# A change to a kernel

A Trainium2 kernel in raw Bass. Each change is traced through the code before it is run; then its result is given, and at the end why.

## The inputs

From the reference program:

~~~python
D_MODEL = 1024
BATCH = 1
SEQ = 512
DEPTH = 1
DEC_BATCH = 8
DEC_SEQ = 8
PAST_LEN = 1024
PAGE_SIZE = 128
POOL_WIDTH = D_MODEL // 2
POOL_WINDOWS = (2, 4, 8, 16)
POOL_GROUPS = len(POOL_WINDOWS)
POOL_GROUP_WIDTH = POOL_WIDTH // POOL_GROUPS
POOL_STATE = max(POOL_WINDOWS) - 1
HEAD_DIM = 64
N_HEADS = (D_MODEL - POOL_WIDTH) // HEAD_DIM
N_KV = 2
REP = N_HEADS // N_KV
NSA_WIDTH = N_HEADS * HEAD_DIM
KV_WIDTH = N_KV * HEAD_DIM
L_CMP = 32
STRIDE = 16
L_SEL = 64
TOP_N = 16
WINDOW = 512
N_BUCKETS = 32
MAX_DIST = 128
D_FF = ((8 * D_MODEL // 3 + 127) // 128) * 128
IN_WIDTH = POOL_WIDTH + NSA_WIDTH + 6 * KV_WIDTH + 3 * N_HEADS
ALPHA = (2.0 * DEPTH) ** 0.25
BETA = (8.0 * DEPTH) ** -0.25
Q_BLOCK = 64
LN_EPS = 1e-5
NEG = -1e30
kernel_name = "hymba_pool_nsa_macaron_decode_step"
~~~

The reference program's inputs, by name, type and shape:

~~~text
x_prompt: float32 [1, 512, 1024]
x_sample: float32 [8, 8, 1024]
c_prompt: float32 [1, 1024]
c_sample: float32 [8, 1024]
cache_k_cmp: float32 [1, 80, 128, 2, 64]
cache_v_cmp: float32 [1, 80, 128, 2, 64]
cache_k_slc: float32 [1, 80, 128, 2, 64]
cache_v_slc: float32 [1, 80, 128, 2, 64]
page_table: int32 [8, 8]
state_k_win: float32 [1, 8, 512, 2, 64]
state_v_win: float32 [1, 8, 512, 2, 64]
state_pool: float32 [1, 8, 15, 512]
w_ada: float32 [1, 1024, 9216]
b_ada: float32 [1, 9216]
ln_gain: float32 [1, 3, 1024]
ln_bias: float32 [1, 3, 1024]
w_ffn1_in: float32 [1, 1024, 5632]
w_ffn1_out: float32 [1, 2816, 1024]
w_ffn2_in: float32 [1, 1024, 5632]
w_ffn2_out: float32 [1, 2816, 1024]
w_in: float32 [1, 1024, 1816]
w_phi_k1: float32 [1, 2048, 64]
w_phi_k2: float32 [1, 64, 64]
w_phi_v1: float32 [1, 2048, 64]
w_phi_v2: float32 [1, 64, 64]
cmp_pos: float32 [1, 32, 64]
w_pool: float32 [1, 4, 128, 128]
pool_scale: float32 [1, 512]
w_out: float32 [1, 1024, 1024]
rel_bias: float32 [8, 32]
~~~

## The kernel

This version passes the check below. Parts that the changes do not touch are left out, as marked.

~~~python
from contextlib import ExitStack
import numpy as np
import concourse.bass as bass
from concourse import mybir
F32 = mybir.dt.float32
F32R = mybir.dt.float32r
I32 = mybir.dt.int32
ALU = mybir.AluOpType
ACT = mybir.ActivationFunctionType
AX = mybir.AxisListType
P = 128
D = 1024
KT = D // P
TP = 512
# ... lines 15 to 17 left out
T = TP + TS
HT = T // 2
# ... lines 20 to 23 left out
NH, NG, REP, DH = 8, 2, 4, 64
# ... lines 25 to 44 left out
OUTK = (8, 7, 7)
# ... lines 46 to 54 left out
PV_BADA, PV_G, PV_B, PV_PS = 0, 72, 96, 120
PV_N = 124
SHIFT = (0, 24, 48)
SCALE = (8, 32, 56)
# ... lines 59 to 67 left out
def build(nc, x_prompt, x_sample, c_prompt, c_sample, cache_k_cmp, cache_v_cmp, cache_k_slc, cache_v_slc,
# ... lines 69 to 73 left out
    ds = bass.ds
    with ExitStack() as ctx:
        def sb(name, shape, dt=F32, where=ctx):
            return where.enter_context(nc.sbuf_tensor(name, shape, dt))
        def sem(name):
            return ctx.enter_context(nc.semaphore(name))
# ... lines 80 to 84 left out
        ADA = sb("ADA", [P, 72, NC])
        PV = sb("PV", [P, PV_N])
        CT = sb("CT", [P, KT, 32])
        SEL = sb("SEL", [P, NC])
        IDN = sb("IDN", [P, P])
# ... lines 90 to 92 left out
        T2 = sb("T2", [P, 2, T])
# ... lines 94 to 97 left out
        MU = sb("MU", [P, T])
        RS = sb("RS", [P, T])
# ... lines 100 to 124 left out
        ps = ctx.enter_context(nc.psum_tensor("ps", [P, 8, 512], F32))
# ... lines 126 to 231 left out
        def product(pe, n, wslot, uslot, k0, nk, RH, RL, first, last, made=None, hook=None):
# ... lines 233 to 252 left out
        def split_args(ph, j, it=None, per=0):
# ... lines 254 to 383 left out
        def ln_act(act, i, mod):
# ... lines 385 to 389 left out
            for m in range(KT):
                act.wait_ge(normed, KT * i + m + 1)
                if mod is None:
                    nc.scalar.activation(XT[:, m, :], XT[:, m, :], ACT.Identity,
                                         bias=PV[:, PV_B + 8 * i + m:PV_B + 8 * i + m + 1],
                                         scale=PV[:, PV_G + 8 * i + m:PV_G + 8 * i + m + 1]).then_inc(ln_out, 1)
# ... lines 396 to 401 left out
                nc.scalar.activation(T2[:, m % 2, 0:TP], XT[:, m, 0:TP], ACT.Identity, bias=ADA[:, SHIFT[mod] + m, 0:1],
                                     scale=ADA[:, SCALE[mod] + m, 0:1]).then_inc(xn_read, 1)
                act.wait_ge(us_ready, KT * (mod - 1) + m + 1)
                act.wait_ge(xn_read, KT * (mod - 1) + m + 1)
                nc.scalar.activation(UH[:, m, :], T2[:, m % 2, :], ACT.Copy).then_inc(uh_done, 1)
        def ln_pool(pool, i, mod):
# ... lines 408 to 413 left out
            def modulated(m):
# ... lines 415 to 423 left out
                nc.gpsimd.tensor_tensor(us, us, sh, ALU.add).then_inc(us_ready, 1)
            if mod is not None:
                for m in range(KT):
                    modulated(m)
                for m in range(KT):
                    pool.wait_ge(xn_read, KT * (mod - 1) + m + 1)
                    nc.gpsimd.tensor_scalar(XT[:, m, :], XT[:, m, :], PV[:, PV_G + 8 * i + m:PV_G + 8 * i + m + 1],
                                            PV[:, PV_B + 8 * i + m:PV_B + 8 * i + m + 1], ALU.mult, ALU.add).then_inc(ln_out, 1)
        def residual(dve, m, s, gate, count):
# ... lines 433 to 439 left out
            nc.vector.tensor_tensor(buf[:, TP:T].rearrange("p (b t) -> p b t", b=NB),
                                    ps[:, 2 * s + 1, TP - HT:HT].rearrange("p (b t) -> p b t", b=NB),
                                    g[:, 0, 1:NC].unsqueeze(2).to_broadcast([P, NB, NI]),
                                    ALU.mult).then_inc(slot_free[s], 1)
# ... lines 444 to 448 left out
        def ffn_pe(pe, i):
# ... lines 450 to 470 left out
            def out_body(it, ada):
                for s in range(2):
                    pe.wait_ge(slot_free[s], SL0[b][s] + 1 + it)
                    k0 = 0
# ... lines 475 to 488 left out
            for s in range(2):
                pe.wait_ge(slot_free[s], SL0[b][s] + 1 + it)
                k0 = 0
# ... lines 492 to 527 left out
        def in_act(act, i, a, it, j, nxt):
# ... lines 529 to 533 left out
            if j % 2 == 0:
                act.wait_ge(chunk_mm, CH0[a] + it * 4 + (j + 3))
                nc.scalar.activation(tok2(MU[:, :]), psv(0), ACT.Silu).then_inc(slot_free[0], 1)
            else:
                act.wait_ge(slot_free[1], SL0[a][1] + 2 + it * 2 + j // 2)
                nc.scalar.activation(HH[:, ds(f, 1), :], T2[:, 0, :].unsqueeze(1), ACT.Copy).then_inc(hh_done, 1)
            if i == 1 and j == 3:
                ada_copy(act, it * 2 + (ADA_PRE + 1), 1, 1)
        def in_dve(dve, i, a, it, j, nxt):
# ... lines 543 to 545 left out
            if j % 2 == 1:
# ... lines 547 to 549 left out
                nc.vector.tensor_tensor(tok2(T2[:, 0, :]), tok2(MU[:, :]), psv(1), ALU.mult).then_inc(slot_free[1], 1)
                dve.wait_ge(hh_done, FT * (i - 1) + 1 + f)
                nc.vector.tensor_tensor(HL[:, ds(f, 1), :], T2[:, 0, :].unsqueeze(1),
                                        HH[:, ds(f, 1), :].bitcast(F32), ALU.subtract).then_inc(hl_done, 1)
        def ffn_dve(dve, i):
# ... lines 555 to 581 left out
            dve.sem_inc(stat_in, 1)
            it, q = KT // 2 - 1, 2 * i - 2
            for j in range(6):
# ... lines 585 to 591 left out
                elif j == 2:
# ... lines 593 to 595 left out
                    dve.sem_inc(stat_in, 1)
# ... lines 597 to 608 left out
        def ffn_sp(sp, i, w1, w2):
# ... lines 610 to 624 left out
            def out_body(it, ada):
                for j in range(6):
                    slot = (CH0[b] + j) % 2
                    c = j % 3
                    k0, nk = sum(OUTK[:c]), OUTK[c]
# ... lines 630 to 641 left out
        def ada_load(sp, n, half):
            sp.wait_ge(ada_mm, n * 2 + (half + 1))
            sp.dma_start(AW[:, half, :].rearrange("p (k n) -> p k n", k=4),
                         wav[:, 4 * half:4 * half + 4, ds(n * ACOL, ACOL)]).then_inc(ada_full[half], 16)
        def ada_part(pe, n, odd, half, pre=None):
# ... lines 647 to 654 left out
            for k in range(4):
                mm = nc.tensor.matmul(ps[32 * k:32 * k + 32, 6 + odd, 0:ACOL], CT[:, 4 * half + k, :],
                                      src[:, k * ACOL:(k + 1) * ACOL], start=(half == 0), stop=(half == 1),
                                      tile_position=(0, 32 * k))
            mm.then_inc(ada_mm, 1)
        def ada_add(pe, n, odd, bank, col, src=T2[:, 1, 0:2 * ACOL]):
# ... lines 661 to 665 left out
        def ada_copy(act, n, odd, late, dst=T2[:, 1, 0:2 * ACOL]):
            act.wait_ge(ada_mm, n * 2 + 4)
            act.wait_ge(ada_sum, n + 1 + late)
            nc.scalar.activation(dst[:, odd * ACOL:(odd + 1) * ACOL], ps[:, 6 + odd, 0:ACOL], ACT.Copy).then_inc(ada_s, 1)
# ... lines 670 to 691 left out
        def ada_evac_out(dve):
            dve.wait_ge(ada_sum, 2 + ADA_PRE + 1 + ADA_IN + ADA_OUT)
            ada_evac(2 * (ADA_PRE + ADA_IN), 5, 0, 2 * ADA_OUT)
            nc.vector.tensor_scalar(ADA[:, SCALE[2]:SCALE[2] + 8, :], ADA[:, SCALE[2]:SCALE[2] + 8, :], 1.0, None, ALU.add)
            nc.vector.tensor_scalar(ADA[:, GATE[2]:GATE[2] + 8, :], ADA[:, GATE[2]:GATE[2] + 8, :], 0.5, None, ALU.mult)
            nc.vector.drain()
# ... lines 698 to 704 stand in the diff
        NAT = v1["NAT"].rearrange("p (t n) -> p t n", t=5)
        NATP = v1["PX"][:, 0:1024].rearrange("p (t n) -> p t n", t=2)
        MKC, MVC, MKS, MVS, MKW, MVW, MG = 8, 9, 10, 11, 12, 13, 14
# ... lines 708 to 721 left out
        def attn_sp(sp):
# ... lines 723 to 772 left out
            sp.dma_start(WPL[:, :, :], w_pool[0].rearrange("g p n -> p g n")).then_inc(wpl_in, 16)
# ... lines 774 to 778 left out
            for b in range(2):
                sp.dma_start(AWF[64 * b:64 * b + 64, 0:PAST + NI],
                             bass.AP(BTD.tensor, EOFF - 7, [[BTW, NH], [1, NI], [1, PAST + NI]])).then_inc(sb_in, 16)
                sp.dma_start(AWF[64 * b:64 * b + 64, 1032:1032 + WIN + NI],
                             bass.AP(BWD.tensor, EOFF - 7, [[BWW, NH], [1, NI], [1, WIN + NI]])).then_inc(sb_in, 16)
# ... lines 784 to 794 left out
            with sp.Fori(0, 4) as it:
                sp.wait_ge(sk_t, it * 6 + 6)
                for b in range(2):
# ... lines 798 to 800 left out
                    sp.dma_start(KWN[:, b], state_k_win[0, ds(it * 2 + b, 1)].rearrange("a (j p) g d -> p (a j) (g d)", p=P)).then_inc(kwn_full, 16)
# ... lines 802 to 804 left out
        def attn_pool(pool):
# ... lines 806 to 816 left out
            nc.gpsimd.memset(VCP[:, :], 0.0).then_inc(phi_zero, 1)
            nc.gpsimd.memset(v1["QB"][:, :], 0.0)
            for c in range(3):
                pool.dma_start(GD[c].rearrange("b h i -> h b i"),
                               QT[NH * c:NH * c + NH, MG, TP:T].rearrange("h (b i) -> h b i", b=NB)).then_inc(gd_out, 16)
# ... lines 822 to 826 left out
            for k, (dp, dsm) in enumerate(((p_kc, s_kc), (p_vc, s_vc), (p_ks, s_ks), (p_vs, s_vs), (p_kw, s_kw), (p_vw, s_vw))):
# ... lines 828 to 831 left out
                pool.dma_start(dp[0, 0].rearrange("(t p) g d -> p t (g d)", p=P), NAT[:, 0:4, c:c + P]).then_inc(kv_out, 16)
                row = dsm[0] if k < 4 else dsm[0, :, WIN - NI:WIN]
                pool.dma_start(row.rearrange("b t g d -> b t (g d)"), NAT[0:TS, 4, c:c + P]).then_inc(kv_out, 16)
# ... lines 835 to 851 left out
            for g, w in enumerate(POOLW):
# ... lines 853 to 866 left out
                nc.gpsimd.tensor_scalar(nxt[:, 16 + w - 1:528], cur[:, 16 + w - 1:528], 1.0 / w, 0.0, ALU.mult, ALU.add)
                nc.gpsimd.tensor_tensor(nxt[:, 16:16 + w - 1], cur[:, 16:16 + w - 1], RCN[:, 0:w - 1], ALU.mult)
                nc.gpsimd.tensor_scalar(ns_[:, :, PST:23], cs_[:, :, PST:23], 1.0 / w, 0.0, ALU.mult, ALU.add)
                pool.drain()
# ... lines 871 to 886 stand in the diff
                nc.gpsimd.tensor_copy(QBS.rearrange("p (b n) -> p b n", b=2), QB[:, ds(it * 2, 2), :])
                nc.gpsimd.tensor_copy(KCSS[:, 0:2 * CS], KCS[:, ds(it * (2 * CS), 2 * CS)])
                nc.gpsimd.tensor_copy(KTS[:, :, PAST:PAST + NI], QT[:, MKS, ds(it * 16 + TP, 16)].rearrange("p (b i) -> p b i", b=2))
                nc.gpsimd.tensor_copy(KTW[:, :, WIN:WIN + NI],
                                      QT[:, MKW, ds(it * 16 + TP, 16)].rearrange("p (b i) -> p b i", b=2)).then_inc(sq_copy, 1)
                pool.wait_ge(sav_done, it + 1)
                for b in range(2):
                    pool.dma_start(VWN[:, b], state_v_win[0, ds(it * 2 + b, 1)].rearrange("a (j p) g d -> p (a j) (g d)", p=P)).then_inc(vwn_full, 16)
                    for j in range(NPG):
                        page = pool.value_load(IX[0:1, ds(it * 16 + (b * NPG + j), 1)], min_val=0, max_val=79)
                        pool.dma_start(VSN[:, b, j, :], cache_v_slc[0, ds(page, 1)].rearrange("a p g d -> (a p) (g d)")).then_inc(vsn_full, 16)
                nc.gpsimd.tensor_copy(VCSS[0:CS], VCN[0:CS, ds(it * 2, 2), :])
                nc.gpsimd.tensor_copy(VNWS[0:NI], VNW[0:NI, ds(it * 2, 2)]).then_inc(sv_copy, 1)
# ... lines 900 to 913 left out
        def nat_act(act, k0, k1):
            for k in range(k0, k1, 2):
# ... lines 916 to 918 left out
                nc.scalar.activation(dst[0:n], ps[0:n, k % 4, 0:len(tiles) * P], ACT.Copy).then_inc(nat_a, 1)
# ... lines 920 to 925 left out
        def attn_pe(pe):
# ... lines 927 to 945 left out
            nc.tensor.transpose(ps[:, 5, 0:LP], POSN[0:LP, :], IDN[0:LP, 0:LP]).then_inc(pos_t, 1)
# ... lines 947 to 978 left out
            pe.wait_ge(cp_ready, 1)
            for h in range(NH):
                mm = nc.tensor.transpose(ps[:, 2 + h // 4, (h % 4) * P:(h % 4 + 1) * P],
                                         v1["PCX"][:, h * P:(h + 1) * P], IDN[:, :])
                if h % 4 == 3:
# ... lines 984 to 1039 stand in the diff
                    pe.wait_ge(pm_done, g - 1)
                for h in range(2):
                    mm = nc.tensor.matmul(ps[:, 4 + 2 * (g % 2) + h, 0:HT], WPL[:, g, :], QT[:, g, h * HT:(h + 1) * HT],
# ... lines 1043 to 1050 stand in the diff
                for k in range(6):
                    pe.wait_ge(sk_a, it * 6 + (k + 1))
                    for j in range(4):
                        src = KSN[:, k // 2, 4 * (k % 2) + j, :] if k < 4 else KWN[:, k - 4, j, :]
                        mm = nc.tensor.transpose(ps[:, 4 + k % 2, j * P:(j + 1) * P], src, IDN[:, :])
                    mm.then_inc(sk_t, 1)
            def pair_pe(it, last):
# ... lines 1058 to 1074 left out
                nc.tensor.transpose(ps[:, 6, 0:P], SX[:, XC0:XC0 + P], IDN[:, :]).then_inc(sct, 1)
# ... lines 1076 to 1119 left out
                nc.tensor.transpose(ps[:, 6, 256:384], OW[:, :], IDN[:, :]).then_inc(so_t, 1)
# ... lines 1121 to 1133 left out
        def attn_act(act):
            a = "w_in"
            def evac(m, s, scale, n):
                act.wait_ge(chunk_mm, n + 3)
                dst = QT[:, ds(m, 1), :].rearrange("p a (h t) -> p (a h) t", h=2)
                nc.scalar.activation(dst, psv(s), ACT.Copy, scale=scale).then_inc(slot_free[s], 1)
# ... lines 1140 to 1151 left out
            nc.scalar.activation(tok2(QT[0:24, MG, :]), ps[0:24, 0:2, 0:HT], ACT.Sigmoid).then_inc(slot_free[0], 1)
            act.drain()
            act.sem_inc(win_done, 15)
# ... lines 1155 to 1157 left out
            nc.scalar.activation(GN.rearrange("p c h t -> p (c h) t"),
                                 ps[:, 4, 0:P].rearrange("p (t n) -> p n t", t=4)[:, 0:24, :], ACT.Copy).then_inc(gn_ready, 1)
            act.wait_ge(spn_t, 1)
            nc.scalar.activation(EXS.rearrange("p g b t -> p (g b t)"), ps[:, 6, 0:480], ACT.Copy).then_inc(exs_ready, 1)
# ... lines 1162 to 1166 left out
            nc.scalar.activation(G[:, 0:4, :], GS[:, 0:4, ::-1], ACT.Copy).then_inc(rev_done, 1)
# ... lines 1168 to 1177 left out
            nc.scalar.activation(PCX[:, :, :, :].rearrange("p h t c -> p (h t c)"),
                                 PCX[:, :, :, :].rearrange("p h t c -> p (h t c)"), ACT.Exp).then_inc(ct2_ready, 1)
            act.wait_ge(sb_in, 64)
            nc.scalar.activation(SBI[:, :], AWF[:, 0:PAST + NI][:, ::-1], ACT.Copy)
            nc.scalar.activation(WBI[:, :], AWF[:, 1032:1032 + WIN + NI][:, ::-1], ACT.Copy).then_inc(rev_done, 1)
            act.wait_ge(ix_in, 16)
# ... lines 1184 to 1205 stand in the diff
                nc.scalar.activation(tok2(QT[:, g, :]), ps[:, b:b + 2, 0:HT], ACT.Copy,
                                     scale=PV[:, PV_PS + g:PV_PS + g + 1]).then_inc(pm_done, 1)
            def keys(it):
                act.wait_ge(ss_mm, it + 1)
                for k in range(6):
                    act.wait_ge(sk_t, it * 6 + (k + 7))
                    dst = KTS[:, k // 2, 512 * (k % 2):512 * (k % 2) + 512] if k < 4 else KTW[:, k - 4, 0:512]
                    nc.scalar.activation(dst, ps[:, 4 + k % 2, :], ACT.Copy).then_inc(sk_a, 1)
            def pair_act(it, load, last):
                act.wait_ge(scx, it + 1)
                nc.scalar.activation(SX[:, XC0:XC0 + CS], SX[:, XC0:XC0 + CS], ACT.Exp, bias=NMC, scale=-1.0,
                                     accum_out=SSUM[:, 0:1]).then_inc(scp, 1)
                act.wait_ge(sct, it + 1)
                act.wait_ge(sav_done, it + 1)
                nc.scalar.activation(SPC[0:CS, :], ps[0:CS, 6, 0:P], ACT.Copy).then_inc(spc_ev, 1)
                act.wait_ge(sx_win, it + 1)
                nc.scalar.activation(SX[:, XW0:XC0], SX[:, XW0:XC0], ACT.Exp, bias=NMW, scale=-1.0,
                                     accum_out=SSUM[:, 2:3]).then_inc(sp_win, 1)
                act.wait_ge(sp_t, it * 4 + 1)
                nc.scalar.activation(SPT[:, 0:512], ps[:, 4, :], ACT.Copy).then_inc(sp_a, 1)
# ... lines 1226 to 1228 left out
                nc.scalar.activation(SX[:, 0:PAST + NI], SX[:, 0:PAST + NI], ACT.Exp, bias=NMS, scale=-1.0,
                                     accum_out=SSUM[:, 1:2]).then_inc(sp_slc, 1)
                act.wait_ge(sp_t, it * 4 + 3)
                nc.scalar.activation(SPT[:, 1024:1536], ps[:, 4, :], ACT.Copy).then_inc(sp_a, 1)
# ... lines 1233 to 1235 left out
                for g in range(2):
                    so = nc.scalar.activation(QT[64 * g:64 * g + 64, 4:8, ds(it * 16 + TP, 16)].rearrange("p r (b i) -> p r b i", b=2),
                                              ps[0:64, 6, 256:384].rearrange("p (b g r i) -> p g r b i", b=2, g=2, r=4)[:, g],
                                              ACT.Copy)
                so.then_inc(so_a, 1)
            keys(0)
            key_pages_act(act, 1)
            with act.Fori(0, 2) as it:
                pair_act(it, True, False)
# ... lines 1245 to 1251 stand in the diff
                nc.scalar.activation(UH[:, m, :], QT[:, m, :], ACT.Copy).then_inc(uh_done, 1)
            for j in range(8):
                if j == KT - 1:
# ... lines 1255 to 1258 left out
        def attn_dve(dve):
# ... lines 1260 to 1286 left out
                nc.vector.tensor_tensor(v1["PCX"][:, g * 512:g * 512 + 512], ps[:, g, :], v1["CB"][:, g * 512:g * 512 + 512], ALU.add)
            nc.vector.drain()
            nc.vector.tensor_reduce(NM8[:, :, :], PCX[:, :, :, :], AX.X, ALU.min)
            nc.vector.drain()
            nc.vector.tensor_tensor(PCX[:, :, :, :], NM8[:, :, :].unsqueeze(3).to_broadcast([P, NH, 4, 32]), PCX[:, :, :, :],
                                    ALU.subtract).then_inc(cx_ready, 1)
            dve.wait_ge(ct2_ready, 1)
            nc.vector.tensor_reduce(SUMC[:, :, :], PCX[:, :, :, :], AX.X, ALU.add)
# ... lines 1295 to 1352 stand in the diff
            nc.vector.memset(OW[:, :], 0.0)
            nc.vector.memset(SX[:, XC0 + CS:XC0 + P], 0.0)
            dve.wait_ge(gr_in, 96)
            nc.vector.drain()
            with dve.Fori(0, 4) as it:
                dve.wait_ge(sc_mm, it + 1)
                nc.vector.tensor_tensor(SX[:, XC0:XC0 + CS], ps[:, 3, 16:16 + CS], SBI[:, 31:31 + STR * (CS - 1) + 1:STR], ALU.add)
                nc.vector.drain()
                nc.vector.tensor_reduce(NMC, SX[:, XC0:XC0 + CS], AX.X, ALU.min).then_inc(scx, 1)
# ... lines 1362 to 1367 left out
                nc.vector.scalar_tensor_tensor(out=cx, in0=cx, scalar=TINY, in1=cx, op0=ALU.is_ge, op1=ALU.mult).then_inc(spc_n, 1)
# ... lines 1369 to 1372 left out
                nc.vector.tensor_reduce(NMW, SX[:, XW0:XC0], AX.X, ALU.min).then_inc(sx_win, 1)
# ... lines 1374 to 1394 left out
                nc.vector.tensor_reduce(NMS, SX[:, 0:PAST + NI], AX.X, ALU.min).then_inc(sx_slc, 1)
# ... lines 1396 to 1412 left out
                nc.vector.tensor_tensor(OW[:, 0:DH], OW[:, 0:DH], SO[:, 2], ALU.add).then_inc(ow_ready, 1)
                nc.vector.drain()
            for m in range(KT):
                dve.wait_ge(uh_done, KT * 2 + m + 1)
                nc.vector.tensor_tensor(UL[:, m, :], QT[:, m, :], UH[:, m, :].bitcast(F32), ALU.subtract).then_inc(u_split, 1)
# ... lines 1418 to 1420 left out
            for j in range(8):
# ... lines 1422 to 1435 left out
                if j in (3, KT - 2):
                    nc.vector.drain()
                    dve.sem_inc(stat_in, 1)
# ... lines 1439 to 1450 left out
        KWN = v3["KWN"].rearrange("p (b j n) -> p b j n", b=2, j=4)
        VWN = v3["VWN"].rearrange("p (b j n) -> p b j n", b=2, j=4)
        KTS = v3["KTS"].rearrange("p (b t) -> p b t", b=2)
# ... lines 1454 to 1462 stand in the diff
        GR = v1["GR"][:, 0:12].rearrange("p (a c) -> p a c", a=4)
        QB = v1["QB"].rearrange("p (b n) -> p b n", b=NB)
        WPL = v1["WPL"].rearrange("p (g n) -> p g n", g=4)
        PX = v1["PX"]
        G = v1["G"].rearrange("p (h n) -> p h n", h=NH)
# ... lines 1468 to 1488 stand in the diff
        phi2_full = sem("phi2_full")
        pos_in = sem("pos_in")
        pos_t = sem("pos_t")
# ... lines 1492 to 1504 left out
        spn_in, spn_t, exs_ready = sem("spn_in"), sem("spn_t"), sem("exs_ready")
        pooled = sem("pooled")
        wpl_in = sem("wpl_in")
# ... lines 1508 to 1515 stand in the diff
        VSN = v5["VSN"].rearrange("p (b j n) -> p b j n", b=2, j=NPG)
        VCSS = v5["VCSS"].rearrange("p (b n) -> p b n", b=2)
        VNWS = v5["VNWS"].rearrange("p (b c n) -> p b c n", b=2, c=2)
        SO = v5["SO"].rearrange("p (c n) -> p c n", c=3)
        XW0, XC0 = PAST + NI, PAST + NI + WIN + NI
        SSUM, RSS, WS = RS[:, 0:3], RS[:, 3:6], RS[:, 6:9]
        NMC, NMS, NMW, MNI, JM, RC0 = (RS[:, 9 + k:10 + k] for k in range(6))
# ... lines 1523 to 1538 stand in the diff
        sk_t = sem("sk_t")
        sk_a = sem("sk_a")
        ss_mm = sem("ss_mm")
        sct, spc_ev, im1, im_ready, im2 = sem("sct"), sem("spc_ev"), sem("im1"), sem("im_ready"), sem("im2")
        sx_win, sx_slc = sem("sx_win"), sem("sx_slc")
        sp_slc, sp_win = sem("sp_slc"), sem("sp_win")
# ... lines 1545 to 1552 stand in the diff
                          (cache_k_cmp, cache_v_cmp)[kv][0, ds(page, 1)].rearrange("a (t q) g d -> (a t) (q g d)", q=2)
                          ).then_inc(full, 16)
        def prompt_conv(pe, kv):
            pe.wait_ge(pm_ready, 2 * kv + 2)
            for l in range(LP):
                for g in range(NG):
# ... lines 1559 to 1584 left out
        def prompt_blocks(eng, kv):
# ... lines 1586 to 1594 left out
            for g in range(NG):
                if kv:
                    nc.scalar.activation(PM[:, kv, g, :, CP], ps[:, 5, 0:LP], ACT.Copy).then_inc(pm_ready, 1)
                else:
                    nc.vector.tensor_copy(PM[:, kv, g, :, CP], ps[:, 5, 0:LP]).then_inc(pm_ready, 1)
        def compress_evac(eng, kv, q):
            for b in range(NB):
                eng.wait_ge(kt_t, 8 * kv + b + 1)
                if kv:
                    eng.wait_ge(conv_done, 1)
# ... lines 1605 to 1612 left out
        def key_page(eng, it, b, j):
            page = eng.value_load(IX[0:1, ds(it * 16 + (b * NPG + j), 1)], min_val=0, max_val=79)
            eng.dma_start(KSN[:, b, j, :], cache_k_slc[0, ds(page, 1)].rearrange("a p g d -> (a p) (g d)")).then_inc(ksn_full, 16)
# ... lines 1616 to 1619 left out
        def compress_gelu(act, kv):
# ... lines 1621 to 1627 left out
            nc.scalar.activation(HG[:, NB * CS:NB * CS + CP], ps[:, 6 + kv, 0:CP], ACT.Gelu_apprx_tanh,
                                 bias=BV[:, kv:kv + 1]).then_inc(hg_ready, 1)
        block = ctx.enter_context(nc.Block())
        @block.sync
        def _(sp):
# ... lines 1633 to 1642 left out
            sp.dma_start(TAB[0:NH, :], rel_bias).then_inc(tab_in, 16)
# ... lines 1644 to 1662 left out
        def _(pool):
# ... lines 1664 to 1699 left out
            for dst, top in ((BT, BTW - EOFF), (BW, WIN)):
                nc.gpsimd.tensor_copy(dst[0:NH, EOFF:EOFF + ex], TAB[0:NH, 0:ex])
                for b in range(ex, NBKT):
                    lo_, hi_ = runs[b], min(runs[b + 1], top)
                    last = nc.gpsimd.tensor_copy(dst[0:NH, EOFF + lo_:EOFF + hi_],
                                                 TAB[0:NH, b:b + 1].to_broadcast([NH, hi_ - lo_]))
            last.then_inc(bt_ready, 1)
# ... lines 1707 to 1714 stand in the diff
            ln_pool(pool, 2, None)
        @block.scalar
        def _(act):
            act.sem_inc(kt_a, 2)
            act.sem_inc(ada_s, 2)
            act.sem_inc(sk_a, 2)
            act.sem_inc(so_a, 1)
# ... lines 1722 to 1725 left out
            nc.scalar.activation(CT[:, :, 0:NC], ps[:, 6, 0:KT * NC].rearrange("p (k c) -> p k c", c=NC),
                                 ACT.Copy).then_inc(ct_ready, 1)
            def x_evac(f):
                act.wait_ge(x_t, f + 1)
                nc.scalar.activation(XT[:, f, 0:TP], ps[:, 0, :], ACT.Copy)
                nc.scalar.activation(XT[:, f, TP:T], ps[:, 1, 0:TS], ACT.Copy).then_inc(slot_free[0], 1)
# ... lines 1732 to 1758 left out
                y_evac(act, t, 1)
        @block.tensor
        def _(pe):
# ... lines 1762 to 1770 stand in the diff
            pe.wait_ge(consts, 1)
            pe.wait_ge(c_silu, 1)
            for k in range(KT):
                mm = nc.tensor.transpose(ps[:, 6, k * NC:(k + 1) * NC], CSL[0:NC, k * P:(k + 1) * P], IDN[0:NC, 0:NC])
            mm.then_inc(c_t, 1)
            pe.wait_ge(vec_in, 64)
            nc.tensor.transpose(ps[:, 4, 0:PV_N], PVN[0:PV_N, :], IDN[0:PV_N, 0:PV_N]).then_inc(pv_t, 1)
# ... lines 1778 to 1785 left out
            for f in range(KT):
# ... lines 1787 to 1796 left out
                nc.tensor.transpose(ps[:, 2 * s + 1, 0:TS], XN[0:TS, 4, f * P:(f + 1) * P],
                                    IDN[0:TS, 0:TS]).then_inc(x_t, 1)
# ... lines 1799 to 1837 left out
            mm.then_inc(y_t[1], 1)
        @block.vector
        def _(dve):
# ... lines 1841 to 1849 stand in the diff
            dve.sem_inc(slot_free[1], 1)
            dve.wait_ge(pv_t, 1)
            nc.vector.tensor_copy(PV[:, :], ps[:, 4, 0:PV_N])
            nc.vector.drain()
            def x_evac(f):
                dve.wait_ge(x_t, f + 1)
                nc.vector.tensor_copy(XT[:, f, 0:TP], ps[:, 2, :])
                nc.vector.tensor_copy(XT[:, f, TP:T], ps[:, 3, 0:TS]).then_inc(slot_free[1], 1)
# ... lines 1858 to 1909 left out
~~~

## The check

Each version is built for the chip and then run in the instruction-level simulator with its race detector on. The run must end, and the outputs must be finite and agree with the reference within bounds. A version can fail by a data race, a semaphore race, a deadlock, NaN or inf, wrong values, a read of memory that it has not written, or a refusal by the build. The simulator fills memory that was never written with NaN and refuses most reads of bytes that still belong to an earlier tile.

## Change 1, to the kernel above

~~~diff
--- before.py
+++ after.py
@@ -698,7 +698,7 @@
             ada_fold(2)
         S1 = [("QT", 15 * T), ("NAT", 5 * 768), ("VCN", NB * P), ("KCS", 512), ("KCP", 32), ("VCP", P),
               ("GN", 96), ("QB", 512), ("WPL", 512), ("PX", 1584),
-              ("G", 4096), ("CB", 1024), ("PCX", 1024), ("ONAT", 2048), ("GR", 16)]
+              ("G", 4096), ("CB", 1024), ("PCX", 1024), ("X2", 2048), ("GR", 16)]
         v1 = carve(AR1, AR1N, S1)
         oG = sum(n for _k, n in S1[:10])
         QT = v1["QT"].rearrange("p (m t) -> p m t", m=15)
@@ -871,16 +871,7 @@
                 nc.gpsimd.tensor_tensor(QT[:, g, 0:TP], nxt[:, 16:528], QT[:, g, 0:TP], ALU.subtract)
                 us = QT[:, g, TP:T].rearrange("p (b t) -> p b t", b=NB)
                 nc.gpsimd.tensor_tensor(us, ns_[:, :, PST:23], us, ALU.subtract).then_inc(pooled, 1)
-            with pool.Fori(0, REP) as it:
-                for g in range(NG):
-                    pool.wait_ge(comb[g], it + 2)
-                    o = ONAT[:, :, ds(it * P + g * DH, DH)]
-                    nc.gpsimd.tensor_tensor(o, o, TMPO[g][:, 0], ALU.add)
-                    pool.drain()
-                    nc.gpsimd.tensor_tensor(o, o, TMPO[g][:, 1], ALU.add).then_inc(added[g], 1)
-            pool.drain()
-            pool.sem_inc(on_done, 1)
-            pool.wait_ge(o_t, 4)
+            pool.wait_ge(av_done, 2 * NU)
             pool.wait_ge(vnw_in, 32)
             with pool.Fori(0, 4) as it:
                 pool.wait_ge(ss_mm, it + 1)
@@ -984,56 +975,57 @@
                     mm.then_inc(cpt, 1)
             pe.wait_ge(cpt_a, 1)
             pe.wait_ge(cpt_d, 1)
-            for h in range(NH):
-                for t in range(4):
-                    g, r = h // REP, h % REP
-                    o = r * P + g * DH
-                    mm = nc.tensor.matmul(ps[:, 4 + t, o:o + DH], PTC[32 * t:32 * t + 32, h, :],
-                                          VCP[32 * t:32 * t + 32, g * DH:(g + 1) * DH], start=True, stop=True,
-                                          tile_position=(32 * t, 0))
-            mm.then_inc(ocm, 1)
-            pe.wait_ge(on_init, 4)
-            with pe.Fori(0, REP) as it:
-                pe.wait_ge(qs_ready, it + 1)
-                def scores(i):
-                    g, t, br = item(i)
-                    pe.wait_ge(x_ready, it * 16 + (i + 1))
-                    n = (t + 1) * P
-                    nc.tensor.matmul(ps[:, i % 4, 0:n], QS[64 * g:64 * g + 64, t * P:(t + 1) * P],
+            def scores(u, br):
+                r, t = step(u)
+                n = (t + 1) * P
+                for g in range(NG):
+                    i = 2 * br + g
+                    if u:
+                        pe.wait_ge(x_ready, 4 * (u - 1) + i + 1)
+                    nc.tensor.matmul(ps[:, i, 0:n], QT[64 * g:64 * g + 64, 4 + r, t * P:(t + 1) * P],
                                      QT[64 * g:64 * g + 64, (MKS, MKW)[br], 0:n], start=True, stop=True).then_inc(s_mm, 1)
-                def turn(i):
-                    g, t, br = item(i)
-                    pe.wait_ge(p_ready, it * 16 + (i + 1))
+            def turn(u, br):
+                r, t = step(u)
+                if u or br:
+                    pt_wait(pe, *((u, 0) if br else (u - 1, 1)))
+                for g in range(NG):
+                    pe.wait_ge(pn_ready, 4 * u + 2 * br + g + 1)
                     for k in range(t + 1):
-                        mm = nc.tensor.transpose(ps[:, 4 + i % 2, k * P:(k + 1) * P], X[:, i % 4, k * P:(k + 1) * P], IDN[:, :])
-                    mm.then_inc(t_done, 1)
-                def values(i):
-                    g, t, br = item(i)
-                    pe.wait_ge((pt_a, pt_d)[i % 2], it * 8 + (i // 2 + 1))
-                    if i < 2:
-                        pe.wait_ge(comb[g], it + 1)
-                    o, c = (br * 4 + t) * DH, (MVS, MVW)[br] - MKC
-                    for k in range(t + 1):
-                        mm = nc.tensor.matmul(ps[:, 6 + g, o:o + DH], PT[:, i % 2, k * P:(k + 1) * P],
-                                              NAT[:, k, c * P + g * DH:c * P + (g + 1) * DH], start=(k == 0), stop=(k == t))
-                    mm.then_inc(av_done, 1)
-                scores(0)
-                scores(1)
-                for u in range(0, 16, 2):
-                    for step, i in ((scores, u + 2), (values, u - 2), (turn, u)):
-                        if 0 <= i < 16:
-                            step(i)
-                            step(i + 1)
-                values(14)
-                values(15)
-            pe.wait_ge(on_done, 1)
-            for r in range(REP):
-                for t in range(4):
-                    mm = nc.tensor.transpose(ps[:, r, t * P:(t + 1) * P], ONAT[:, t, r * P:(r + 1) * P], IDN[:, :])
-                mm.then_inc(o_t, 1)
+                        mm = nc.tensor.transpose(ps[:, 4 + g, k * P:(k + 1) * P], X[xslot(u, 2 * br + g)][:, k * P:(k + 1) * P],
+                                                 IDN[:, :])
+                mm.then_inc(t_done, 1)
+            def values(u, br):
+                r, t = step(u)
+                pt_wait(pe, u, br)
+                out, c = ps[:, 6 + r % 2, t * P:(t + 1) * P], (MVS, MVW)[br] - MKC
+                if br == 0:
+                    if u % 4 == 0 and r >= 2:
+                        pe.wait_ge(o_a, r - 1)
+                    for g in range(NG):
+                        nc.tensor.matmul(out[64 * g:64 * g + 64], VCP[32 * t:32 * t + 32, g * DH:(g + 1) * DH],
+                                         PTC[32 * t:32 * t + 32, REP * g + r, :], start=True, stop=False,
+                                         tile_position=(32 * t, 64 * g))
+                for k in range(t + 1):
+                    for g in range(NG):
+                        mm = nc.tensor.matmul(out[64 * g:64 * g + 64], NAT[:, k, c * P + g * DH:c * P + (g + 1) * DH],
+                                              PT[br][:, g, k * P:(k + 1) * P], start=False, stop=(br == 1 and k == t))
+                mm.then_inc(av_done, 1)
+            scores(0, 0)
+            scores(0, 1)
+            for u in range(NU + 1):
+                if u:
+                    turn(u - 1, 0)
+                if u > 1:
+                    values(u - 2, 1)
+                if u:
+                    turn(u - 1, 1)
+                if u + 1 < NU:
+                    scores(u + 1, 0)
+                    scores(u + 1, 1)
+                if u:
+                    values(u - 1, 0)
+            values(NU - 1, 1)
             pe.wait_ge(wpl_in, 16)
-            pe.wait_ge(comb[0], 5)
-            pe.wait_ge(comb[1], 5)
             for g in range(4):
                 pe.wait_ge(pooled, g + 1)
                 if g >= 2:
@@ -1043,8 +1035,7 @@
                                           start=True, stop=True)
                 mm.then_inc(pm_mm, 1)
             pe.wait_ge(pm_done, 4)
-            pe.wait_ge(o_a, 2)
-            pe.wait_ge(o_d, 2)
+            pe.wait_ge(o_a, 4)
             def turn_keys(it):
                 pe.wait_ge(ksn_full, it * 256 + 256)
                 pe.wait_ge(kwn_full, it * 32 + 32)
@@ -1184,22 +1175,21 @@
             key_pages_act(act, 0)
             act.wait_ge(cpt, 1)
             nc.scalar.activation(PTC[:, 0:4, :].rearrange("p h n -> p (h n)"), ps[:, 2, :], ACT.Copy).then_inc(cpt_a, 1)
-            with act.Fori(0, REP) as it:
-                for i in range(16):
-                    g, t, br = item(i)
-                    n = (t + 1) * P
-                    act.wait_ge(x_ready, it * 16 + (i + 5))
-                    nc.scalar.activation(X[:, i % 4, 0:n], X[:, i % 4, 0:n], ACT.Exp, bias=NMX[:, i:i + 1], scale=-1.0,
-                                         accum_out=SUM[:, g, br, t:t + 1]).then_inc(p_ready, 1)
-                    if i % 2 == 1:
-                        k = i - 1
-                        nk = (item(k)[1] + 1) * P
-                        act.wait_ge(t_done, it * 16 + (k + 5))
-                        act.wait_ge(av_done, it * 16 + (k + 1))
-                        nc.scalar.activation(PT[:, 0, 0:nk], ps[:, 4, 0:nk], ACT.Copy).then_inc(pt_a, 1)
-            for r in range(2):
-                act.wait_ge(o_t, r + 1)
-                nc.scalar.activation(QT[:, 4 + r, 0:TP], ps[:, r, :], ACT.Copy).then_inc(o_a, 1)
+            for u in range(NU + 1):
+                if u:
+                    pt_evac(act, u - 1, 0)
+                if u < NU:
+                    r, t = step(u)
+                    for i in range(4):
+                        x, k = X[xslot(u, i)][:, 0:(t + 1) * P], xslot(u, i)
+                        act.wait_ge(x_ready, 4 * u + i + 1)
+                        nc.scalar.activation(x, x, ACT.Exp, bias=NMX[:, k:k + 1], scale=-1.0,
+                                             accum_out=SUM[:, k:k + 1]).then_inc(p_ready, 1)
+                if u:
+                    pt_evac(act, u - 1, 1)
+                if u % 4 == 1 and u > 1:
+                    o_evac(act, u // 4 - 1)
+            o_evac(act, REP - 1)
             for g in range(4):
                 act.wait_ge(pm_mm, g + 1)
                 b = 4 + 2 * (g % 2)
@@ -1245,7 +1235,6 @@
             pair_act(2, False, False)
             pair_act(3, False, True)
             act.wait_ge(so_a, 5)
-            act.wait_ge(o_d, 2)
             act.wait_ge(pm_done, 4)
             act.wait_ge(kv_out, 16 * KV_STORES)
             for m in range(KT):
@@ -1295,58 +1284,45 @@
             nc.vector.drain()
             nc.vector.reciprocal(WC[:, :, :], SUMC[:, :, :])
             nc.vector.scalar_tensor_tensor(out=v1["PCX"][:, :], in0=v1["CB"][:, :], scalar=BIG / 10, in1=v1["PCX"][:, :],
-                                           op0=ALU.is_lt, op1=ALU.mult).then_inc(cp_ready, 1)
+                                           op0=ALU.is_lt, op1=ALU.mult)
             nc.vector.drain()
             nc.vector.tensor_tensor(WC[:, :, :], WC[:, :, :], GN[:, 0], ALU.mult)
+            nc.vector.drain()
+            nc.vector.tensor_tensor(PCX[:, :, :, :], PCX[:, :, :, :], WC[:, :, :].unsqueeze(3).to_broadcast([P, NH, 4, 32]),
+                                    ALU.mult).then_inc(cp_ready, 1)
             dve.wait_ge(cpt, 2)
             nc.vector.tensor_copy(PTC[:, 4:8, :].rearrange("p h n -> p (h n)"), ps[:, 3, :]).then_inc(cpt_d, 1)
-            nc.vector.drain()
-            nc.vector.tensor_copy(QS, QT[:, 4, 0:TP]).then_inc(qs_ready, 1)
-            for t in range(4):
-                if t == 0:
-                    dve.wait_ge(ocm, 1)
-                nc.vector.tensor_tensor(ONAT[:, t, :].rearrange("p (r g n) -> p r g n", r=REP, g=NG),
-                                        ps[:, 4 + t, :].rearrange("p (r g n) -> p r g n", r=REP, g=NG),
-                                        WC[:, :, t].rearrange("p (g r) -> p r g", g=NG).unsqueeze(3).to_broadcast([P, REP, NG, DH]),
-                                        ALU.mult).then_inc(on_init, 1)
-            nc.vector.drain()
-            with dve.Fori(0, REP) as it:
-                def biased(i):
-                    g, t, br = item(i)
-                    n, s = (t + 1) * P, i % 4
-                    dve.wait_ge(s_mm, it * 16 + (i + 2))
-                    dve.wait_ge(t_done, it * 16 + (i + 1))
-                    nc.vector.tensor_tensor(X[:, s:s + 1, 0:n], ps[:, s:s + 1, 0:n],
-                                            G[:, ds(it + 4 * g, 1), (3 - t) * P:512], ALU.add)
-                    nc.vector.drain()
-                    nc.vector.tensor_reduce(NMX[:, i:i + 1], X[:, s, 0:n], AX.X, ALU.min).then_inc(x_ready, 1)
-                def evac(i):
-                    nk = (item(i)[1] + 1) * P
-                    dve.wait_ge(t_done, it * 16 + (i + 5))
-                    dve.wait_ge(av_done, it * 16 + (i + 1))
-                    nc.vector.tensor_copy(PT[:, 1, 0:nk], ps[:, 5, 0:nk]).then_inc(pt_d, 1)
-                for i in range(16):
-                    biased(i)
-                    if i >= 3 and i % 2 == 1:
-                        evac(i - 2)
-                nc.vector.tensor_copy(QS.unsqueeze(1), QT[:, ds(it + 5, 1), 0:TP]).then_inc(qs_ready, 1)
-                evac(15)
-                for g in range(NG):
-                    dve.wait_ge(av_done, it * 16 + (17 + g))
-                nc.vector.reciprocal(MU[:, 32:48], MU[:, 16:32])
-                nc.vector.drain()
-                for g in range(NG):
-                    nc.vector.tensor_tensor(WGT[:, g], WGT[:, g], GN[:, 1:3, ds(it + 4 * g, 1), :].rearrange("p c a t -> p c (a t)"),
-                                            ALU.mult)
-                nc.vector.drain()
-                dve.wait_ge(pooled, 4)
-                for g in range(NG):
-                    dve.wait_ge(added[g], it + 1)
-                    nc.vector.tensor_tensor(TMPO[g], ps[:, 6 + g, :].rearrange("p (c t n) -> p c t n", c=2, t=4),
-                                            WGT[:, g].unsqueeze(3).to_broadcast([P, 2, 4, DH]), ALU.mult).then_inc(comb[g], 1)
-            for r in range(2, 4):
-                dve.wait_ge(o_t, r + 1)
-                nc.vector.tensor_copy(QT[:, 4 + r, 0:TP], ps[:, r, :]).then_inc(o_d, 1)
+            def biased(u, i):
+                r, t = step(u)
+                n, k = (t + 1) * P, xslot(u, i)
+                dve.wait_ge(s_mm, 4 * u + i + 1)
+                if u >= 2:
+                    dve.wait_ge(t_done, 2 * (u - 2) + i // 2 + 1)
+                nc.vector.tensor_tensor_reduce(out=X[k][:, 0:n], in0=ps[:, i, 0:n], in1=G[:, r + REP * (i % 2), (3 - t) * P:512],
+                                               scale=1.0, scalar=TOP, op0=ALU.add, op1=ALU.min,
+                                               accum_out=NMX[:, k:k + 1]).then_inc(x_ready, 1)
+            def weighted(u):
+                r, t = step(u)
+                k0 = xslot(u, 0)
+                w = WGT[:, k0:k0 + 4]
+                dve.wait_ge(p_ready, 4 * (u + 1))
+                nc.vector.reciprocal(w, SUM[:, k0:k0 + 4])
+                nc.vector.drain()
+                w2 = w.rearrange("p (c g) -> p c g", c=2)
+                nc.vector.tensor_tensor(w2, w2, GN[:, 1:3, r:r + REP + 1:REP, t], ALU.mult)
+                nc.vector.drain()
+                for k in range(k0, k0 + 4):
+                    x = X[k][:, 0:(t + 1) * P]
+                    nc.vector.tensor_scalar(x, x, WGT[:, k:k + 1], None, ALU.mult).then_inc(pn_ready, 1)
+            for u in range(NU + 1):
+                if u:
+                    weighted(u - 1)
+                if u < NU:
+                    for i in range(4):
+                        biased(u, i)
+                if u:
+                    pt_evac(dve, u - 1, 1)
+            dve.wait_ge(av_done, 2 * NU)
             nc.vector.tensor_copy(BD[:, 0:64], SBI[:, 0:64])
             nc.vector.tensor_copy(BD[:, 960:PAST], SBI[:, 960:PAST])
             nc.vector.memset(RSS[:, 0:1], 1.0)
@@ -1454,9 +1430,6 @@
         KTW = v3["KTW"].rearrange("p (b t) -> p b t", b=2)
         base4 = PAST + NI + WIN + NI + 2 * PAST + 4 * WIN
         v4 = carve(AR2[:, base4:AR2N], AR2N - base4, [("X", 4 * 512), ("PT", 2 * 512)])
-        X = v4["X"].rearrange("p (s n) -> p s n", s=4)
-        PT = v4["PT"].rearrange("p (s n) -> p s n", s=2)
-        QS = T2[:, 1, 0:512]
         VCN = v1["VCN"].rearrange("p (b n) -> p b n", b=NB)
         KCS, KCP, VCP = v1["KCS"], v1["KCP"], v1["VCP"]
         GN = v1["GN"].rearrange("p (c h t) -> p c h t", c=3, h=NH)
@@ -1468,21 +1441,20 @@
         CB = v1["CB"].rearrange("p (h t c) -> p h t c", h=NH, t=4)
         PTC = v1["CB"].rearrange("p (h n) -> p h n", h=NH)
         PCX = v1["PCX"].rearrange("p (h t c) -> p h t c", h=NH, t=4)
-        ONAT = v1["ONAT"].rearrange("p (t n) -> p t n", t=4)
+        X = [v[:, q * 512:(q + 1) * 512] for v in (v4["X"], v1["X2"]) for q in range(4)]
+        PT = [v.rearrange("p (g n) -> p g n", g=NG) for v in (v4["PT"], v1["PCX"])]
+        NU, TOP = 4 * REP, 3.0e38
         SPN = T2[:, 1, 0:512]
         EXS = T2[:, 0, 0:480].rearrange("p (g b t) -> p g b t", g=4, b=NB)
         oGS = oG + NH * 512
         GS = AR1[:, oGS:oGS + NH * 512].rearrange("p (h n) -> p h n", h=NH)
         AWF = AW[:, :, :].rearrange("p s n -> p (s n)")
         VNW = AWF.rearrange("p (b c n) -> p b c n", b=NB, c=2)
-        NMX = MU[:, 0:16]
-        SUM = MU[:, 16:32].rearrange("p (g c t) -> p g c t", g=2, c=2)
-        WGT = MU[:, 32:48].rearrange("p (g c t) -> p g c t", g=2, c=2)
+        NMX, SUM, WGT = MU[:, 0:8], MU[:, 16:24], MU[:, 32:40]
         NM8 = MU[:, 48:80].rearrange("p (h t) -> p h t", h=NH)
         SUMC = MU[:, 80:112].rearrange("p (h t) -> p h t", h=NH)
         WC = MU[:, 112:144].rearrange("p (h t) -> p h t", h=NH)
         BV = MU[:, 144:146]
-        TMPO = [v.rearrange("p (c t n) -> p c t n", c=2, t=4) for v in (T2[:, 0, 0:512], RS[:, 0:512])]
         GD = nc.dram_tensor("gate_dram", [3, NB, NH, NI], F32, kind="Internal").ap()
         phi_zero = sem("phi_zero")
         phi_full = sem("phi_full")
@@ -1508,8 +1480,6 @@
         pm_mm, pm_done = sem("pm_mm"), sem("pm_done")
         cs_mm, cx_ready, cp_ready, ct2_ready = sem("cs_mm"), sem("cx_ready"), sem("cp_ready"), sem("ct2_ready")
         cpt, cpt_a, cpt_d = sem("cpt"), sem("cpt_a"), sem("cpt_d")
-        ocm = sem("ocm")
-        on_init = sem("on_init")
         v5 = carve(AR1[:, oG:AR1N], 8192, [("SX", PAST + NI + WIN + NI + P), ("SPT", 14 * P), ("BD", PAST), ("VSN", 2 * PAST), ("KCSS", P),
                                              ("VCSS", 2 * P), ("VNWS", 4 * P), ("QBS", P), ("SPC", P), ("SO", 192), ("OW", P)])
         SX, SPT, BD, KCSS, QBS, SPC, OW = (v5[k] for k in ("SX", "SPT", "BD", "KCSS", "QBS", "SPC", "OW"))
@@ -1523,16 +1493,14 @@
         EQ, DR, IM, IM2 = RS[:, 20:34], RS[:, 36:50], RS[:, 52:69], RS[:, 72:89]
         gd_out, gr_in, vnw_in = sem("gd_out"), sem("gr_in"), sem("vnw_in")
         qb_ready = sem("qb_ready")
-        qs_ready = sem("qs_ready")
+        pn_ready = sem("pn_ready")
         s_mm = sem("s_mm")
         x_ready = sem("x_ready")
         p_ready = sem("p_ready")
         t_done = sem("t_done")
         pt_a, pt_d = sem("pt_a"), sem("pt_d")
         av_done = sem("av_done")
-        comb = [sem("comb0"), sem("comb1")]
-        added = [sem("added0"), sem("added1")]
-        on_done, o_t, o_a, o_d = sem("on_done"), sem("o_t"), sem("o_a"), sem("o_d")
+        o_a = sem("o_a")
         ksn_full, kwn_full, vsn_full, vwn_full = sem("ksn_full"), sem("kwn_full"), sem("vsn_full"), sem("vwn_full")
         sq_copy, sv_copy = sem("sq_copy"), sem("sv_copy")
         sc_mm, scx, scp, spc_n = sem("sc_mm"), sem("scx"), sem("scp"), sem("spc_n")
@@ -1545,8 +1513,31 @@
         sp_t, sp_a, sp_d = sem("sp_t"), sem("sp_a"), sem("sp_d")
         sav_done, so_comb = sem("sav_done"), sem("so_comb")
         ow_ready, so_t, so_a = sem("ow_ready"), sem("so_t"), sem("so_a")
-        def item(i):
-            return i % 2, (3, 2, 0, 1)[i // 4], (i // 2) % 2
+        def step(u):
+            return u // 4, 3 - u % 4
+        def xslot(u, i):
+            return 4 * (u % 2) + i
+        def pt_on_act(u, br):
+            return br == 0 or step(u)[1] == 3
+        def pt_count(u, br):
+            pairs = [(v, c) for v in range(u + 1) for c in range(2) if (v, c) <= (u, br)]
+            return sum(pt_on_act(*p) == pt_on_act(u, br) for p in pairs)
+        def pt_wait(pe, u, br):
+            pe.wait_ge(pt_a if pt_on_act(u, br) else pt_d, pt_count(u, br))
+        def pt_evac(eng, u, br):
+            if pt_on_act(u, br) != (eng is nc.scalar):
+                return
+            n = (step(u)[1] + 1) * P
+            eng.wait_ge(t_done, 2 * u + br + 1)
+            if u:
+                eng.wait_ge(av_done, 2 * (u - 1) + br + 1)
+            if eng is nc.scalar:
+                nc.scalar.activation(PT[br][:, :, 0:n], ps[:, 4:6, 0:n], ACT.Copy).then_inc(pt_a, 1)
+            else:
+                nc.vector.tensor_copy(PT[br][:, :, 0:n], ps[:, 4:6, 0:n]).then_inc(pt_d, 1)
+        def o_evac(act, r):
+            act.wait_ge(av_done, 8 * (r + 1))
+            nc.scalar.activation(QT[:, 4 + r, 0:TP], ps[:, 6 + r % 2, :], ACT.Copy).then_inc(o_a, 1)
         def page_load(eng, kv, b, j, full):
             page = eng.value_load(IX[0:1, ds(b * NPG + j, 1)], min_val=0, max_val=79)
             eng.dma_start(PG[64 * (j % 2):64 * (j % 2) + 64, ds(b + NB * kv, 1), j // 2, :],
@@ -1707,8 +1698,6 @@
             pool.wait_ge(bt_ready, 1)
             pool.dma_start(BTD, BT[0:NH, :]).then_inc(bt_out, 16)
             pool.dma_start(BWD, BW[0:NH, :]).then_inc(bt_out, 16)
-            for g in range(2):
-                pool.sem_inc(added[g], 1)
             ln_pool(pool, 0, 1)
             attn_pool(pool)
             ln_pool(pool, 1, 2)
@@ -1762,9 +1751,6 @@
             pe.sem_inc(chunk_mm, 2)
             pe.sem_inc(ada_mm, 2)
             pe.sem_inc(ada_sum, 2)
-            pe.sem_inc(s_mm, 1)
-            pe.sem_inc(t_done, 4)
-            pe.sem_inc(av_done, 2)
             pe.sem_inc(sk_t, 6)
             pe.sem_inc(ss_mm, 1)
             pe.sem_inc(sav_done, 1)
@@ -1841,9 +1827,6 @@
             dve.sem_inc(split_done, 2)
             dve.sem_inc(hl_done, 1)
             dve.sem_inc(kt_d, 2)
-            dve.sem_inc(x_ready, 4)
-            dve.sem_inc(comb[0], 1)
-            dve.sem_inc(comb[1], 1)
             dve.sem_inc(sx_slc, 1)
             dve.sem_inc(so_comb, 1)
             dve.sem_inc(slot_free[0], 1)
~~~

### Trace

1. The hunks, in order.
- Carve: `ONAT` becomes `X2`, 2048 columns both ways.
- Pool: the loop that adds `TMPO` goes, with `on_done` and `o_t`; `pool.wait_ge(av_done, 2 * NU)` stands in.
- PE: scores go to banks 0-3, transposes to 4-5, and accumulation (compressed, selected and window branches) to bank `6 + r % 2`. The `comb` waits before the pooling matmuls go; `o_a` 4 replaces `o_a`/`o_d` 2 after them.
- ACT: an unrolled loop of Exp, `pt_evac` and `o_evac`; the `o_d` wait goes.
- DVE: weights are folded into PCX before `cp_ready`; `biased`, `weighted` and `pt_evac` are unrolled. The waits on `pooled`, `added` and `ocm` go.
- Views: eight X slots, two PT buffers (`v4["PT"]` and `v1["PCX"]`), NMX/SUM/WGT of 8 columns. `QS` and `TMPO` go.
- Semaphores: `pn_ready` is new and several go, with their initial increments.

2. Space. `X2` has `ONAT`'s width, so no carve grows. Offsets from oG: G 0-4096, CB 4096-5120, PCX 5120-6144, X2 6144-8192. GS starts at 4096 with 8 x 512 columns, so it covers CB, PCX and X2. Is GS read after X2 is written? CB and PCX hold scores before the new loop starts, and X2 is first written by DVE at `biased(1, 0)`, the engine that also wrote ONAT first. The reader of GS[:, 4:8] is left out, so this stays undecided and carries no weight.

3. Compressed branch. `PCX * WC` follows two drains, and `cp_ready` now sits on that multiply. PE waits `cp_ready` 1, then transposes each head to [32t+c, q]. `PTC[32 * t:32 * t + 32, REP * g + r, :]` as moving operand with VCP [32, 64] gives [64, 128], the shape of `out[64 * g:64 * g + 64]`. PTC overwrites CB after `cpt`, which follows the last read of CB. The shapes agree.

4. Is an accumulation group broken by another's `start=True`? PE order is values(0,0), values(0,1), values(1,0), and so on: at trip u, `values(u - 2, 1)` precedes `values(u - 1, 0)`. The Trainium skill's PSUM page says a first matmul clears bits for the whole bank on the quadrants written. Groups g=0 (partitions 0-63) and g=1 (64-127) use different quadrants, and each column group of one g closes before the next opens. Data of earlier columns is kept, as only bits are cleared. No fault.

5. Does the chain of waits cycle? First trips: PE scores(0) raises `s_mm` to 4. DVE biased(0) raises `x_ready` to 4, ACT Exp raises `p_ready` to 4, and PE scores(1) waits `x_ready` 1..4. DVE weighted(0) waits `p_ready` 4 and raises `pn_ready` to 4. PE turn(0,0) gives `t_done` 1; ACT `pt_evac(0, 0)` waits 1 and gives `pt_a` 1; turn(0,1) waits `pt_a` 1. Step 0 has t = 3, so branch 1 is also on ACT: `pt_a` 2. At u=1 branch 1 is on DVE, `pt_d` 1, after biased(2), whose scores PE issued at trip 1.
Middle: `o_evac(0)` at u=5 waits `av_done` 8, reached by values(3,1), which PE runs at trip 5 before turn(4,1). values(8,0) waits `o_a` 1. Last: `av_done` ends at 32 = 2 * NU. No cycle.

6. Are the X slots and columns reused safely? Slot set u % 2. biased(2, i) waits `t_done` 1 + i // 2, after the transposes that read those slots; NMX was read by Exp earlier in the same chain. SUM for u+2 is written after `x_ready`, which DVE raises after weighted(u). PT[0] rewrite waits `av_done` 2(u-1)+1, which is values(u-1,0). PT[1] lies on PCX, whose last reader is the PE transpose ahead of `t_done` 2. Scores banks 0-3 wait `x_ready`, after DVE read them. These close.

7. Overlay by v5. VSN, KCSS, QBS and the rest lie on PTC, PT[1] and X2. Pool waits `av_done` 32, the last PE read of PT[1] and later than every X access, since Exp precedes `pn_ready`, which precedes the transposes. SX and BD on G are written by DVE after `av_done` 32. Closed.

8. Removed `dve.wait_ge(pooled, 4)`. TMPO used T2[:, 0], where EXS lives, and RS. DVE now writes `RSS` with only `av_done` behind it. Whether pooling touches RS depends on left-out lines; it cannot be settled.

9. Banks 6 and 7 after the loop. Readers: `nc.scalar.activation(QT[:, 4 + r, 0:TP], ps[:, 6 + r % 2, :], ...)`. r=2 reads bank 6, at u=13 on ACT. r=3 reads bank 7, after the loop, behind `act.wait_ge(av_done, 32)`.
Next writer: PE, after `values(NU - 1, 1)` raises `av_done` to 32, runs the pooling matmuls `ps[:, 4 + 2 * (g % 2) + h, 0:HT]`. g=0 writes banks 4 and 5, whose last evacuations were waited for through `pt_wait(pe, 15, ...)`. g=1 writes banks 6 and 7.
What holds g=1 back? Its waits are `wpl_in` 16 (a DMA), `pooled` 2 (Pool), and `if g >= 2` for `pm_done`, which does not apply.

10. Does one of those waits imply that `o_evac(3)` is done? `pooled` comes from Pool work placed before Pool's `av_done` wait, with nothing from ACT's last evacuation behind it. `wpl_in` is a DMA load. The latest ACT signal that PE has seen is `pt_a` for step (15, 0); (15, 1) has t = 0, so it is on DVE. In ACT's program `o_evac(2)` at u=13 comes before that `pt_a`, so bank 6 is covered. `o_evac(3)` comes after it, so bank 7 is not. `pe.wait_ge(o_a, 4)` stands after all four pooling groups and after `pm_done` 4, too late. Inside the loop PE waits only up to `o_a` 2 (r = 3).
So the g=1, h=1 matmul writes bank 7, columns 0:288, on all partitions, while ACT may still read bank 7, columns 0:512. The removed `pe.wait_ge(comb[0], 5)` and `pe.wait_ge(comb[1], 5)` held exactly this place: those incremented after DVE read banks 6 and 7.

11. Could timing hide it? The two g=0 matmuls lie between, and ACT may well finish first, but that is duration, not an order. The Trainium skill's PSUM page says two engines on one bank and quadrant must be kept apart by a semaphore, and that the hardware does not arbitrate. A race detector that follows semaphores sees a PE write and an ACT read with no edge between them.

12. Operands elsewhere: `tensor_tensor_reduce` on DVE takes one PSUM input and one SBUF input, and ACT and DVE evacuations read PSUM into SBUF; GpSimd touches no PSUM.

13. Weighing. The RS and GS questions hang on unseen lines. The missing edge between `o_evac(3)` and the second pooling matmul pair is on every schedule, entirely in printed lines. The build and the loop before it look sound, so the forecast is a data race on PSUM bank 7.

Verdict before the run: it fails with a data race (chance of passing: 7 in 100).

### Result

The version failed with a data race.

~~~text
PsumBankConflict: PSUM bank conflict (core 0): Activation READ(ps) and the earlier PE WRITE(ps) both use PSUM bank 7, partitions 0-31, and nothing orders them: the earlier instruction is PE instruction #5121 and engine Activation is only synchronized with PE instructions through #5117.
Prior Instruction I-6931 :  PE Matmult out=[dt.float32@ps_set+3584:[[4096, 128], [1, 288]]] in=[dt.float32@AR1_set+864:[[25344, 128], [1, 288]], dt.float32@AR1_set+14912:[[25344, 128], [1, 128]]] start_tensor_calc=True stop_tensor_calc=True tile_size=(128, 128) tile_position=(0, 0)  update:S[pm_mm]++1
Current Instruction I-3617 : ACT Activation wait:S[av_done]>=32 out=[dt.float32@AR1_set+4032:[[25344, 128], [1, 512]]] in=[dt.float32@ps_set+3584:[[4096, 128], [1, 512]], 0, 1, 0] func=ActivationFunctionType.Copy  update:S[o_a]++1
~~~

## Trying a fix

Step 10 found this fault. The message's PE Matmult, updating `pm_mm`, is g=1, h=1 of pooling on bank 7 (offset 3584), columns 0:288. The ACT Copy waiting `av_done` 32 is `o_evac(REP - 1)`. PE must wait `o_a` 4 before pooling, where the `comb` waits stood.

~~~diff
--- before.py
+++ after.py
@@ -1027,4 +1027,5 @@
             values(NU - 1, 1)
             pe.wait_ge(wpl_in, 16)
+            pe.wait_ge(o_a, 4)
             for g in range(4):
                 pe.wait_ge(pooled, g + 1)
@@ -1036,5 +1037,4 @@
                 mm.then_inc(pm_mm, 1)
             pe.wait_ge(pm_done, 4)
-            pe.wait_ge(o_a, 4)
             def turn_keys(it):
                 pe.wait_ge(ksn_full, it * 256 + 256)
~~~

`o_a` 4 follows ACT's last reads of banks 6 and 7, so both g=1 writes are ordered. No cycle arises: `o_evac(3)` needs only `av_done` 32, which PE has issued, and ACT waits for `pm_mm` afterwards. The moved wait still guards PE's later writes to banks 6 and 7. The main remaining risk is DVE's early write of `RSS` without `pooled`, if left-out pooling lines use RS; stopping at bank 7 could have hidden that. Chance of passing: 76 in 100.

The patched version passed the check.

The run bears out `o_a` 4 as the missing order, and the simulator reports nothing behind it, the forecast's `RSS` risk included; the patched version was not run on a chip. This cures the fault. It gives up the overlap of `o_evac(3)` with the g = 0 matmuls, which write banks 4 and 5 and did not need the wait; placing it before g = 1 would also do, untested.

## Why change 1 failed

The deciding rule, from the Trainium skill's PSUM page, is that two engines on one bank and quadrant need a semaphore between them. In the passing kernel `pe.wait_ge(comb[0], 5)` and `pe.wait_ge(comb[1], 5)` supplied it, behind DVE's reads of banks 6 and 7. A chip could be harmed, depending on timing: overlap raises `PSUM_COLLISION`, and a write that lands before the read replaces attention output (not run).

The trace in hindsight. The forecast was right, and steps 9 and 10 decided it. Two slips, neither touching the verdict. Step 2 says that CB holds scores; the code adds `v1["CB"]` to the scores in PSUM and writes the sum to PCX, so CB holds the added term. Step 7 says "SX and BD on G". BD spans columns 3472 to 4496 from oG and G ends at 4096, so BD's last 400 columns lie on CB, now PTC; `av_done` 32 covers them as well. Steps 2 and 8 rested on left-out lines and said so. The patched version keeps X2 and goes without the dropped `pooled` wait, and it passes, which settles both doubts for the simulator.

To carry over. When a change moves the last read of a PSUM bank to another engine and drops the old waits, look for an order, by one wait or a chain of waits, from the new reader's last read to each later write that another engine makes to the same bank and quadrant. Here the `pt_a` wait gave bank 6 such an order indirectly, and bank 7 had none; a wait placed after the write does not help.
